# A change to a kernel

A Trainium2 kernel in Tile for eight cores. Each change is traced through the code before it is run; then its result is given, and at the end why.

## The inputs

From the reference program:

~~~python
D_MODEL = 1024
BATCH = 1
SEQ = 1024
DEPTH = 1
A_WIDTH = D_MODEL // 2
A_HEAD = 64
A_HEADS = A_WIDTH // A_HEAD
A_DECAY_RANK = 64
A_ICLR_RANK = 64
A_GATE_RANK = 128
GN_EPS = 64e-5
B_WIDTH = D_MODEL // 2
B_BLOCKS = 8
B_BLOCK = B_WIDTH // B_BLOCKS
CONV_WIDTH = 4
LRU_C = 8.0
IN_COLS = 3 * A_WIDTH + 2 * B_WIDTH + 2 * D_MODEL
N_GROUPS = 4
EXPERTS_PER_GROUP = 8
N_EXPERTS = N_GROUPS * EXPERTS_PER_GROUP
TOP_K = 2
D_EXPERT = 256
EPS = 1e-6
kernel_name = 'hybrid_rwkv7_rglru_hmoe_adaln'
~~~

The reference program's inputs, by name, type and shape, before any split over the cores:

~~~text
x: bfloat16 [1, 1024, 1024]
c: bfloat16 [1, 1024]
w_ada: bfloat16 [1, 1024, 6144]
b_ada: bfloat16 [1, 6144]
g_mix: bfloat16 [1, 1024]
w_in: bfloat16 [1, 1024, 4608]
mu_rkv: bfloat16 [1, 1536]
mu_wag: bfloat16 [1, 3, 1024]
w0: bfloat16 [1, 512]
w1: bfloat16 [1, 1024, 64]
w2: bfloat16 [1, 64, 512]
a0: bfloat16 [1, 512]
a1: bfloat16 [1, 1024, 64]
a2: bfloat16 [1, 64, 512]
g1: bfloat16 [1, 1024, 128]
g2: bfloat16 [1, 128, 512]
k_k: bfloat16 [1, 512]
k_a: bfloat16 [1, 512]
r_k: bfloat16 [1, 8, 64]
lnx_g: bfloat16 [1, 512]
lnx_b: bfloat16 [1, 512]
conv_w: bfloat16 [1, 4, 1, 512]
conv_b: bfloat16 [1, 512]
w_rgate: bfloat16 [1, 8, 64, 64]
b_rgate: bfloat16 [1, 512]
w_igate: bfloat16 [1, 8, 64, 64]
b_igate: bfloat16 [1, 512]
lam: bfloat16 [1, 512]
p_a: bfloat16 [1, 512, 1024]
p_b: bfloat16 [1, 512, 1024]
w_out: bfloat16 [1, 1024, 1024]
g_ffn: bfloat16 [1, 1024]
w_rg: bfloat16 [1, 1024, 4]
b_rg: bfloat16 [1, 4]
w_re: bfloat16 [1, 1024, 32]
b_re: bfloat16 [1, 32]
w1e: bfloat16 [1, 32, 1024, 256]
w3e: bfloat16 [1, 32, 1024, 256]
w2e: bfloat16 [1, 32, 256, 1024]
g_final: bfloat16 [1024]
w_ada_f: bfloat16 [1024, 2048]
b_ada_f: bfloat16 [2048]
~~~

## The kernel

This version passes the check below. Parts that the changes do not touch are left out, as marked.

~~~python
import math
from concourse import mybir
import concourse.bass as bass
from concourse.libnrt import PhysicalAddress
from concourse.replica_groups import get_dma_mask_from_physical, logical_to_physical_core_id
from concourse.kernels.custom_comms.mesh import tile_mesh_alltoall_device, tile_mesh_allgather_device
A = mybir.AluOpType
F = mybir.ActivationFunctionType
BF = mybir.dt.bfloat16
F32 = mybir.dt.float32
I32 = mybir.dt.int32
U32 = mybir.dt.uint32
ALLC = ("core_a", "core_b", "hbm")
G8 = [list(range(8))]
CW = 0.5 * math.exp(-0.5)
OFFS = {'Aak': 0,
 'Arb': 159776,
 'Ark': 161824,
 'Bt': 170016,
 'FT': 184352,
 'Gs': 143360,
 'H8': 88576,
 'Kt': 172064,
 'Lh': 32768,
 'M': 141312,
 'N': 141312,
 'No32': 145408,
 'No64': 147456,
 'Nt': 143360,
 'Pa': 192544,
 'Pb': 163872,
 'Pi': 63584,
 'Pm': 149504,
 'Psi': 145408,
 'Q0': 192544,
 'Q1': 196640,
 'Q2': 163872,
 'Qt0': 194592,
 'Qt1': 198688,
 'Qt2': 143360,
 'R': 28736,
 'Ro': 30816,
 'Sc': 61536,
 'St': 81920,
 'T1': 163872,
 'T1t': 165920,
 'T2': 200736,
 'T3': 165920,
 'T4': 186400,
 'T5': 194592,
 'T5t': 196640,
 'T6t': 165920,
 'Tt2': 141312,
 'Tt3': 184352,
 'Tt4': 188448,
 'Vt': 167968,
 'W': 86528,
 'X': 137216,
 'Y': 151584,
 'Y0': 157728,
 'ar': 133120,
 'av': 186400,
 'b16': 135168,
 'b1hl': 129184,
 'b2row': 36864,
 'b32': 135424,
 'bb': 18464,
 'bias': 211104,
 'blk': 207008,
 'bon': 133120,
 'bq': 188448,
 'brf': 210336,
 'brt': 18464,
 'bt0': 54112,
 'bt1': 54624,
 'bt_': 20512,
 'btmp': 28992,
 'bu0': 54368,
 'bu1': 54880,
 'c4': 44032,
 'ca': 37216,
 'cen': 208032,
 'chl': 174112,
 'csum': 38912,
 'cur': 45088,
 'cv': 210752,
 'cwa': 43008,
 'cws': 50240,
 'cwt': 44288,
 'cwv': 44160,
 'cx': 31808,
 'dg': 76896,
 'dl': 16416,
 'eg': 36864,
 'eid': 38912,
 'eidi': 50304,
 'eps': 211072,
 'ev': 16384,
 'fo0': 38912,
 'fo1': 39936,
 'fs': 102400,
 'fsq': 30720,
 'g1row': 133120,
 'g2row': 32768,
 'g2s': 135808,
 'gat': 153632,
 'gb': 151584,
 'gbn': 141312,
 'gbs': 33184,
 'gc': 36960,
 'ge': 36864,
 'gf': 33152,
 'gg': 135168,
 'gl': 155680,
 'gq': 32896,
 'h2b': 40960,
 'h2t': 32768,
 'hb': 202784,
 'heT0': 49152,
 'heT1': 49664,
 'hhl': 129024,
 'hin': 211200,
 'ho': 24608,
 'id2': 209376,
 'idb': 208864,
 'idf': 206496,
 'idx': 50176,
 'io11': 210944,
 'io128': 207520,
 'io20': 210848,
 'j128': 210496,
 'jofs': 211168,
 'k2': 155680,
 'kf': 16416,
 'kkn': 57440,
 'kt_': 16416,
 'la': 30784,
 'lane': 35968,
 'lg': 16416,
 'lm': 44032,
 'lnb': 143360,
 'lnk': 55392,
 'lp': 57440,
 'lt': 40960,
 'lv': 86016,
 'lw': 53344,
 'lwF': 53344,
 'm01': 133120,
 'm018': 210624,
 'm1g': 55136,
 'm1s': 53600,
 'm1t': 53632,
 'm2g': 210144,
 'm2s': 65536,
 'm2t': 4096,
 'm4': 44288,
 'mNb': 137984,
 'mT32': 138496,
 'mT64': 138752,
 'mTR': 137216,
 'mTb': 138240,
 'mg': 81920,
 'mhalf': 129088,
 'mhl': 90112,
 'minc': 137728,
 'mix': 122880,
 'mk': 126976,
 'mlow': 53600,
 'mod1': 129024,
 'mod2': 143872,
 'mt': 143360,
 'mup': 53856,
 'nid': 81024,
 'oh': 32768,
 'onesb': 209632,
 'onesf': 205984,
 'pab': 32768,
 'rbias': 126976,
 'rcv': 0,
 'rkk': 163872,
 'rs0': 129216,
 'rstd': 129248,
 'rt': 44416,
 'rv': 34816,
 's1': 129152,
 's2row': 38912,
 'sc_': 32768,
 'sdat': 35712,
 'sfrow': 36864,
 'sge': 32896,
 'sh01': 126976,
 'sh10': 83968,
 'shrow': 34816,
 'slot': 33024,
 'sq2': 98304,
 'sqd': 122880,
 'sqk': 53344,
 'sqs': 118784,
 'ss': 129120,
 'ssum': 35712,
 'sv': 2048,
 't8': 44480,
 'ta': 59488,
 'tg': 114688,
 'th0': 47104,
 'th1': 48128,
 'th_c': 37184,
 'thr': 211136,
 'ti': 184352,
 'tile_f': 36000,
 'tl': 31872,
 'tmq0': 61536,
 'tmq1': 16416,
 'tmq2': 2048,
 'toh': 35520,
 'tr': 0,
 'ustr': 209888,
 'v1a': 53344,
 'v1b': 209120,
 'v1t': 208544,
 'v1u': 88064,
 'v2': 81792,
 'v2d': 28736,
 'vals': 35904,
 'vc': 36896,
 'vct': 37152,
 'vid': 211008,
 'w13': 0,
 'w2a': 65536,
 'w2s': 135680,
 'wa1': 32800,
 'wa2': 32800,
 'wgc0': 81920,
 'wgc1': 90112,
 'wgc2': 98304,
 'wgc3': 106496,
 'whi': 66656,
 'win': 61536,
 'wl': 114688,
 'wlo': 71776,
 'wout': 49152,
 'wrf': 204832,
 'wrg': 81536,
 'wrs': 141312,
 'wrt': 22560,
 'x1T': 32768,
 'x1t': 94208,
 'xT': 0,
 'x_sb': 16416,
 'xc': 59488,
 'xc2': 24608,
 'xch': 26656,
 'xg0': 174112,
 'xg1': 176160,
 'xg2': 178208,
 'xg3': 180256,
 'xg4': 182304,
 'xgT0': 38912,
 'xgT1': 40960,
 'xm0': 20512,
 'xm1': 76896,
 'xm2': 114688,
 'xo': 28736,
 'xown': 190496,
 'ya': 88064,
 'yb': 159776,
 'yc': 81920,
 'yrv': 122880,
 'ysd': 137216,
 'ysq': 161824,
 'yt0': 43008,
 'yt1': 45056,
 'zer': 157728}
def input_shard_spec():
    c1 = (None, ALLC)
    return {
        "w0": c1, "a0": c1, "k_k": c1, "k_a": c1, "r_k": (None, ALLC, None), "lnx_g": c1, "lnx_b": c1,
        "conv_w": (None, None, None, ALLC), "conv_b": c1, "b_rgate": c1, "b_igate": c1, "lam": c1,
        "w2": (None, None, ALLC), "a2": (None, None, ALLC), "g2": (None, None, ALLC),
        "w_rgate": (None, ALLC, None, None), "w_igate": (None, ALLC, None, None),
    }
def kernel(tc, ins, outs):
    nc = tc.nc
    V, S, PE, PL, SY = nc.vector, nc.scalar, nc.tensor, nc.gpsimd, nc.sync
    pid = nc.partition_id()
    ins = {k: v[:] for k, v in ins.items()}
    outs = [o[:] for o in outs]
    with tc.sbuf_pool(name="sb", bufs=1) as sb, tc.psum_pool(name="ps", bufs=8) as pp:
        def T(name, shape, dt=F32):
            return sb.tile(shape, dt, name=name, tag=name, offset=OFFS[name])
        ps_n = [0]
        def PS(dt=F32):
            ps_n[0] += 1
            return pp.tile([128, 512 if dt == F32 else 1024], dt, name="ps%d" % ps_n[0], tag="ps")
        H = [slice(0, 64), slice(64, 128)]
        mm = PE.matmul
        with tc.manual_schedule():
            row = lambda ap: ap.flatten().rearrange("(r c) -> r c", c=128)
            off = {}
            def vec_tile(name, src, eng):
                o = 0
                t = T(name, [sum(k for _, k in src), 128], BF)
                for n, k in src:
                    off[n] = (name, o)
                    eng.dma_start(out=t[o:o + k, :], in_=row(ins[n]))
                    o += k
                return t
            vc = vec_tile("vc", [("c", 8)], SY)
            wa1 = T("wa1", [128, 8, 256], BF)
            wada = ins["w_ada"][0].rearrange("(k p) c -> p k c", p=128)
            S.dma_start(out=wa1[:], in_=wada[:, :, bass.ds(pid * 256, 256)])
            x_sb = T("x_sb", [128, 8, 1024], BF)
            def xload(i):
                SY.dma_start(out=x_sb[:, 2 * i:2 * i + 2, :], in_=ins["x"][0, i * 256:(i + 1) * 256, :].rearrange("(a p) d -> p a d", p=128))
            xload(0)
            v1a = vec_tile("v1a", [("g_mix", 8), ("b_ada", 48), ("mu_wag", 24)], SY)
            xload(1)
            m1s = T("m1s", [128, 2])
# ... lines 319 to 321 left out
            def late_loads():
                gate = nc.dram_tensor("gate_m1", [128, 2], F32)
                SY.dma_start(out=gate[:], in_=m1s[:])
                for q in (0, 1):
                    SY.dma_start(out=win[:, :, q, :], in_=wv[:, :, bass.ds(pid * 64 + 512 * q, 64)])
                xload(2)
                xload(3)
                for n, lo, hi in (("w1", 0, 64), ("a1", 64, 128), ("g1", 128, 256)):
                    SY.dma_start(out=wl[:, :, lo:hi], in_=ins[n][0].rearrange("(k p) c -> p k c", p=128))
                for q in (3, 2, 4):
                    SY.dma_start(out=win[:, :, q, :], in_=wv[:, :, bass.ds(pid * 64 + 512 * q, 64)])
            onesf = T("onesf", [128, 128])
            PL.memset(onesf[:], 1.0)
            idf = T("idf", [128, 128])
            PL.affine_select(idf[:], onesf[:], [[-1, 128]], A.is_equal, 0.0, base=0, channel_multiplier=1)
            mhalf = T("mhalf", [128, 8])
            V.memset(mhalf[:], -0.5)
            eps = T("eps", [128, 4])
            V.memset(eps[:, 0:1], 1e-12)
# ... lines 341 to 350 left out
            V.tensor_copy(idb[:], idf[:])
            mk = T("mk", [128, 1024], BF)
            PL.memset(mk[:], 1.0)
            PL.memset(mk[:, 0:1], 0.0)
            pv = PS(BF)
            PE.transpose(pv[:, 0:8], vc[:], idb[0:8, 0:8])
            vct = T("vct", [128, 8])
            V.tensor_copy(vct[:], pv[:, 0:8])
            VCA = lambda n, lo, hi: (v1t if off[n][0] == "v1a" else v1u)[:, off[n][1] + lo:off[n][1] + hi]
            VC = lambda n, j=0: VCA(n, 8 * j, 8 * j + 8)
            th_c = T("th_c", [128, 8])
            S.activation(th_c[:], vct[:], F.Tanh, scale=0.5)
            ca = T("ca", [128, 8])
            V.scalar_tensor_tensor(ca[:], th_c[:], 1.0, vct[:], A.add, A.mult)
            V.tensor_scalar(ca[:], ca[:], 0.5, None, A.mult)
            chl = T("chl", [128, 8, 2], BF)
            V.tensor_copy(chl[:, :, 0], ca[:])
            V.tensor_tensor(chl[:, :, 1], ca[:], chl[:, :, 0], A.subtract)
            def xtrans(i):
                pt = PS(BF)
                for k in range(8):
                    PE.transpose(pt[:, k * 128:(k + 1) * 128], x_sb[:, i, k * 128:(k + 1) * 128], idb[:])
                V.tensor_copy(xT[:, :, 1 + i * 128:1 + (i + 1) * 128], pt[:].rearrange("p (k c) -> p k c", k=8))
            ss = T("ss", [128, 8])
            sqs = T("sqs", [128, 1024])
            sqd = T("sqd", [128, 1024])
            def xsq(i, eng):
                if eng is S:
                    S.activation(sqs[:], x_sb[:, i, :], F.Square, accum_out=ss[:, i:i + 1])
                else:
                    V.scalar_tensor_tensor(sqd[:], x_sb[:, i, :], 1.0, x_sb[:, i, :], A.mult, A.mult, accum_out=ss[:, i:i + 1])
            xsq(0, S)
            xsq(1, S)
# ... lines 384 to 393 left out
            m1g = T("m1g", [128, 8, 2])
            tile_mesh_allgather_device(tc, m1g[:], m1s[:], "R P F -> S P R F", replica_groups=G8)
            late_loads()
            v2 = T("v2", [18, 64], BF)
# ... lines 398 to 410 left out
            for h in H:
                SY.dma_start(out=wrg[h, 0, :], in_=ins["w_rgate"][0, 0])
                SY.dma_start(out=wrg[h, 1, :], in_=ins["w_igate"][0, 0])
            w2s = T("w2s", [128, 64], BF)
            SY.dma_start(out=w2s[0:64, :], in_=ins["w2"][0])
            SY.dma_start(out=w2s[64:128, :], in_=ins["a2"][0])
            g2s = T("g2s", [128, 64], BF)
            SY.dma_start(out=g2s[:], in_=ins["g2"][0])
            v1b = vec_tile("v1b", [("g_ffn", 8), ("g_final", 8), ("b_ada_f", 16)], SY)
            wgc = [T("wgc%d" % b, [128, 8, 512], BF) for b in range(4)]
# ... lines 421 to 429 left out
            mup = T("mup", [128, 64])
            minc = T("minc", [128, 64])
            for h in range(2):
                PL.affine_select(mlow[H[h], :], onesf[H[h], 0:64], [[-1, 64]], A.is_gt, 0.0, base=0, channel_multiplier=1)
                PL.affine_select(mup[H[h], :], onesf[H[h], 0:64], [[1, 64]], A.is_gt, 0.0, base=0, channel_multiplier=-1)
                PL.affine_select(minc[H[h], :], onesf[H[h], 0:64], [[1, 64]], A.is_ge, 0.0, base=0, channel_multiplier=-1)
            b16 = T("b16", [128, 4, 16])
            b32 = T("b32", [128, 2, 32])
            for h in range(2):
                t1 = T("bt%d" % h, [128, 4, 16])
                PL.affine_select(t1[H[h], :, :], onesf[H[h], 0:64].rearrange("p (a b) -> p a b", a=4), [[-16, 4], [0, 16]], A.is_ge, 0.0, base=0, channel_multiplier=1)
                PL.affine_select(b16[H[h], :, :], t1[H[h], :, :], [[16, 4], [0, 16]], A.is_ge, 0.0, base=15, channel_multiplier=-1)
                t2 = T("bu%d" % h, [128, 2, 32])
                PL.affine_select(t2[H[h], :, :], onesf[H[h], 0:64].rearrange("p (a b) -> p a b", a=2), [[-32, 2], [0, 32]], A.is_ge, 0.0, base=0, channel_multiplier=1)
                PL.affine_select(b32[H[h], :, :], t2[H[h], :, :], [[32, 2], [0, 32]], A.is_ge, 0.0, base=31, channel_multiplier=-1)
            b16f = b16[:].rearrange("p a b -> p (a b)")
            b32f = b32[:].rearrange("p a b -> p (a b)")
            mNb = T("mNb", [128, 64])
            mTb = T("mTb", [128, 64])
            mT32 = T("mT32", [128, 64])
            mT64 = T("mT64", [128, 64])
            mTR = T("mTR", [128, 2, 64])
            m01 = T("m01", [128, 8, 64])
            PL.memset(m01[:], 1.0)
            PL.memset(m01[:, :, 0:1], 0.0)
            pv1 = PS(BF)
            PE.transpose(pv1[:, 0:80], v1a[:], idb[0:80, 0:80])
# ... lines 457 to 462 left out
            V.tensor_copy(id2[64:128, :], idf[64:128, 64:128])
            V.scalar_tensor_tensor(mNb[:], mlow[:], -1.0, b16f, A.mult, A.mult)
            V.scalar_tensor_tensor(mTb[:], mup[:], -1.0, b16f, A.mult, A.mult)
            V.scalar_tensor_tensor(mT32[:], mup[:], -1.0, b32f, A.mult, A.mult)
            V.scalar_tensor_tensor(mT64[:], mup[:], -1.0, mT32[:], A.mult, A.subtract)
            V.tensor_tensor(mT32[:], mT32[:], mTb[:], A.subtract)
            V.tensor_scalar(mTR[:, 0, :], mup[:], -1.0, None, A.mult)
            V.tensor_copy(mTR[:, 1, :], minc[:])
            mod1 = T("mod1", [128, 16])
            V.tensor_tensor(mod1[:], m1g[:].rearrange("p r f -> p (r f)"), VCA("b_ada", 0, 16), A.add)
            b1 = mod1[:, 0:8]
            s1 = T("s1", [128, 8])
            V.scalar_tensor_tensor(s1[:], mod1[:, 8:16], 1.0, VC("g_mix"), A.add, A.mult)
            b1hl = T("b1hl", [128, 8, 2], BF)
            V.tensor_copy(b1hl[:, :, 0], b1)
            V.tensor_tensor(b1hl[:, :, 1], b1, b1hl[:, :, 0], A.subtract)
            whi = T("whi", [128, 8, 320], BF)
            wlo = T("wlo", [128, 8, 320], BF)
            def wscale(k, lo, hi):
                wk = win[:, k, lo:hi, :].rearrange("p q c -> p (q c)")
                S.activation(whi[:, k, lo * 64:hi * 64], wk, F.Copy, scale=s1[:, k:k + 1])
                V.scalar_tensor_tensor(wlo[:, k, lo * 64:hi * 64], wk, s1[:, k:k + 1], whi[:, k, lo * 64:hi * 64], A.mult, A.subtract)
            for k in range(4):
                wscale(k, 0, 2)
# ... lines 487 to 490 left out
            def project(q):
                pq = PS()
                n = 0
                for k in range(8):
                    for w in (whi, wlo):
                        for h in range(2):
                            mm(pq[H[h], :], w[:, k, q * 64:(q + 1) * 64], xT[:, k, 1 + h * 512:1 + (h + 1) * 512], start=n == 0, stop=n == 15)
                        n += 1
                return pq
            def evict(q, pq):
                V.tensor_tensor(cur[:, q, 4:516], pq[:], R[:], A.mult)
                S.activation(cur[:, q, 4:516], cur[:, q, 4:516], F.Identity, bias=bias[:, q:q + 1])
                V.tensor_copy(cur[64:128, q, 0:4], cur[0:64, q, 512:516])
# ... lines 504 to 507 left out
            xsq(7, V)
            lwF = T("lwF", [128, 8, 256])
            PL.tensor_copy(lwF[:, :, 0:128], wl[:, :, 0:128])
            PL.tensor_copy(lwF[:, :, 128:256], wl[:, :, 128:256])
            rs0 = T("rs0", [128, 8])
            V.tensor_scalar(rs0[:], ss[:], 1.0 / 1024, 1e-6, A.mult, A.add)
            rstd = T("rstd", [128, 8])
            PL.tensor_tensor(rstd[:], rs0[:], mhalf[:], A.pow)
            for k in range(8):
                wscale(k, 2, 5)
            for i in range(8):
                if i % 2:
                    S.activation(dg[:, 1 + i * 128:1 + (i + 1) * 128], idf[:], F.Copy, scale=rstd[:, i:i + 1])
                else:
                    V.tensor_scalar(dg[:, 1 + i * 128:1 + (i + 1) * 128], idf[:], rstd[:, i:i + 1], None, A.mult)
            pR = PS()
            for i in range(8):
                mm(pR[H[i // 4], (i % 4) * 128:(i % 4 + 1) * 128], onesf[:, 0:64], dg[:, 1 + i * 128:1 + (i + 1) * 128], start=True, stop=True)
            pRo = PS()
            mm(pRo[:, 0:129], onesf[:], dg[:, bass.ds(pid * 128, 129)], start=True, stop=True)
            pq0 = project(0)
            xo = T("xo", [128, 8, 129], BF)
            V.tensor_copy(xo[:], xT[:, :, bass.ds(pid * 128, 129)])
            Ro = T("Ro", [128, 129])
            V.tensor_copy(Ro[:], pRo[:, 0:129])
            ho = T("ho", [128, 8, 129])
            V.tensor_tensor(ho[:], xo[:], Ro[:].unsqueeze(1).to_broadcast([128, 8, 129]), A.mult)
            for k in range(8):
                if k % 2:
                    S.activation(ho[:, k, :], ho[:, k, :], F.Identity, scale=s1[:, k:k + 1], bias=mod1[:, k:k + 1])
                else:
                    V.tensor_scalar(ho[:, k, :], ho[:, k, :], s1[:, k:k + 1], mod1[:, k:k + 1], A.mult, A.add)
            V.tensor_tensor(ho[:, :, 0], ho[:, :, 0], mk[:, bass.ds(pid * 128, 1)].to_broadcast([128, 8]), A.mult)
            dl = T("dl", [128, 8, 128])
            V.tensor_tensor(dl[:], ho[:, :, 0:128], ho[:, :, 1:129], A.subtract)
            xm = [T("xm%d" % j, [128, 8, 128]) for j in range(3)]
            for k in range(8):
                for j in range(2):
                    V.scalar_tensor_tensor(xm[j][:, k, :], dl[:, k, :], VC("mu_wag", j)[:, k:k + 1], ho[:, k, 1:129], A.mult, A.add)
            PL.tensor_tensor(xm[2][:], dl[:], VC("mu_wag", 2).unsqueeze(2).to_broadcast([128, 8, 128]), A.mult)
            PL.tensor_tensor(xm[2][:], xm[2][:], ho[:, :, 1:129], A.add)
            pb = PS()
            for q in range(5):
                for h in range(2):
                    for k in range(8):
                        mm(pb[H[h], 2 * q:2 * q + 2], win[:, k, q, :], b1hl[:, k, :], start=k == 0, stop=k == 7)
            bt = T("btmp", [128, 10])
            V.tensor_copy(bt[:], pb[:, 0:10])
            bias = T("bias", [128, 5])
            bv = bt[:].rearrange("p (a b) -> p a b", b=2)
            V.tensor_tensor(bias[:], bv[:, :, 0], bv[:, :, 1], A.add)
            v2d = T("v2d", [18, 128], BF)
            V.tensor_copy(v2d[:, 0:64], v2[:])
            V.tensor_copy(v2d[:, 64:128], v2[:])
            pv2 = PS(BF)
            PE.transpose(pv2[:, 0:18], v2d[:], idb[0:18, 0:18])
            cv = T("cv", [128, 18])
            V.tensor_copy(cv[:], pv2[:, 0:18])
            CV = lambda n, j=0: cv[:, c2[n] + j:c2[n] + j + 1]
            cx = T("cx", [128, 16])
            V.tensor_scalar(cx[:, 0:3], cv[:, c2["mu"]:c2["mu"] + 3], -1.0, 1.0, A.mult, A.add)
            V.tensor_scalar(cx[:, 3:5], cv[:, c2["w0"]:c2["w0"] + 2], 0.5, None, A.mult)
            V.tensor_scalar(cx[:, 5:6], CV("k_a"), 0.5, None, A.mult)
            V.tensor_scalar(cx[:, 6:7], CV("k_a"), -0.5, 1.0, A.mult, A.add)
            V.tensor_scalar(cx[:, 7:9], cv[:, c2["b_rgate"]:c2["b_rgate"] + 2], 0.5, None, A.mult)
            tl = T("tl", [128, 4])
            V.tensor_scalar(tl[:, 3:4], CV("lam"), -1.0, 0.0, A.mult, A.max)
            R = T("R", [128, 512])
            V.tensor_copy(R[:], pR[:])
            pL = PS()
            for k in range(8):
                for j in range(2):
                    mm(pL[H[j], 0:128], lwF[:, k, H[j]], xm[j][:, k, :], start=k == 0, stop=k == 7)
            for k in range(8):
                mm(pL[:, 128:256], lwF[:, k, 128:256], xm[2][:, k, :], start=k == 0, stop=k == 7)
            pq3 = project(3)
            mix = T("mix", [128, 3, 512])
            rr_, kk_, vv_ = mix[:, 0, :], mix[:, 1, :], mix[:, 2, :]
            def mixq(q):
                tmq = T("tmq%d" % q, [128, 512])
                S.activation(tmq[:], cur[:, q, 4:516], F.Copy, scale=cx[:, q:q + 1])
                V.scalar_tensor_tensor(mix[:, q, :], cur[:, q, 3:515], CV("mu", q), tmq[:], A.mult, A.add)
            evict(1, pq1)
            evict(0, pq0)
            mixq(1)
            mixq(0)
            la = T("la", [128, 2, 128])
            S.activation(la[0:64, 0, :], pL[0:64, 0:128], F.Tanh)
            V.tensor_copy(la[64:128, 0, :], pL[64:128, 0:128])
            S.activation(la[:, 1, :], pL[:, 128:256], F.Tanh, scale=0.5)
            V.tensor_scalar(la[:, 1, :], la[:, 1, :], 0.5, 0.5, A.mult, A.add)
            lp = T("lp", [128, 2, 2, 128], BF)
            V.tensor_copy(lp[:, 0], la[:])
            V.tensor_tensor(lp[:, 1], la[:], lp[:, 0], A.subtract)
            lg = T("lg", [128, 8, 512], BF)
            tile_mesh_allgather_device(tc, lg[:], lp[:].rearrange("p a b c -> p (a b c)"), "R P F -> S P R F", replica_groups=G8)
            lgv = lg[:].rearrange("p r (a b c) -> p r a b c", a=2, b=2)
            sqk = T("sqk", [128, 512])
            S.activation(sqk[:], kk_, F.Square, scale=CV("k_k"))
            S.activation(tl[:, 0:1], CV("lam"), F.Abs)
            S.preload_act_table_set("natural_log_exp_and_others")
            S.activation(tl[:, 1:2], tl[:, 0:1], F.Exp, scale=-1.0)
            S.activation(tl[:, 2:3], tl[:, 1:2], F.Ln, bias=1.0)
            V.tensor_tensor(cx[:, 9:10], tl[:, 2:3], tl[:, 3:4], A.add)
            V.tensor_scalar(cx[:, 9:10], cx[:, 9:10], 4.0, None, A.mult)
            hhl = T("hhl", [128, 2, 8, 128], BF)
            V.tensor_copy(hhl[:, 0], ho[:, :, 1:129])
            V.tensor_tensor(hhl[:, 1], ho[:, :, 1:129], hhl[:, 0], A.subtract)
            pkk = PS()
            mm(pkk[:], blk[:], sqk[:], start=True, stop=True)
            lnk = T("lnk", [128, 512])
            S.activation(lnk[:], pkk[:], F.Ln, bias=eps[:, 0:1])
            S.activation(lnk[:], lnk[:], F.Exp, scale=-0.5)
            S.preload_act_table_set("exp_and_others")
            kkn = T("kkn", [128, 512])
            V.scalar_tensor_tensor(kkn[:], kk_, CV("k_k"), lnk[:], A.mult, A.mult)
            pq2 = project(2)
            evict(3, pq3)
            xc = T("xc", [128, 512])
            xc2 = T("xc2", [128, 512])
            V.tensor_scalar(xc[:], cur[:, 3, 4:516], CV("conv", 3), CV("conv_b"), A.mult, A.add)
            V.scalar_tensor_tensor(xc2[:], cur[:, 3, 3:515], CV("conv", 2), xc[:], A.mult, A.add)
            V.scalar_tensor_tensor(xc[:], cur[:, 3, 2:514], CV("conv", 1), xc2[:], A.mult, A.add)
            V.scalar_tensor_tensor(xc2[:], cur[:, 3, 1:513], CV("conv", 0), xc[:], A.mult, A.add)
            xch = T("xch", [128, 2, 512], BF)
            S.copy(xch[:, 0, :], xc2[:])
            V.tensor_tensor(xch[:, 1, :], xc2[:], xch[:, 0, :], A.subtract)
            tg = T("tg", [128, 16, 128])
            def gate_units():
                for b in range(4):
                    pgt = PS()
                    for j in range(4):
                        n = 0
                        for k in range(8):
                            for l in range(2):
                                mm(pgt[:, j * 128:(j + 1) * 128], wgc[b][:, k, j * 128:(j + 1) * 128], hhl[:, l, k, :], start=n == 0, stop=n == 15)
                                n += 1
                                if n % 4 == 0:
                                    gdone[b] = (pgt, b * 16 + j * 4 + n // 4)
                                    yield
            gdone = {}
            gu = gate_units()
            def fill(n):
                for _ in range(n):
                    next(gu, None)
            def gate_tanh(b):
                S.activation(tg[:, b * 4:b * 4 + 4, :].rearrange("p a t -> p (a t)"), gdone[b][0][:], F.Tanh, scale=0.5)
            pz, pa, pgg = PS(), PS(), PS()
            for h in range(2):
                for l in range(2):
                    rr = slice(h * 4, h * 4 + 4)
                    mm(pz[H[h], :], w2s[0:64, :], lgv[0:64, rr, l, 0, :], start=l == 0, stop=l == 1)
            for h in range(2):
                for l in range(2):
                    rr = slice(h * 4, h * 4 + 4)
                    mm(pa[H[h], :], w2s[64:128, :], lgv[64:128, rr, l, 0, :], start=l == 0, stop=l == 1)
                    mm(pgg[H[h], :], g2s[:], lgv[:, rr, l, 1, :], start=l == 0, stop=l == 1)
            pq4 = project(4)
            lw = T("lw", [128, 8, 64])
            fl = lambda t: t[:].rearrange("p c t -> p (c t)")
            S.activation(fl(lw), pz[:], F.Tanh, scale=0.5, bias=cx[:, 3:4])
            ta = T("ta", [128, 512])
            S.activation(ta[:], pa[:], F.Tanh, scale=0.5, bias=cx[:, 4:5])
            V.tensor_scalar(lw[:], lw[:], 1.0, None, A.add)
            Sc = T("Sc", [128, 8, 64])
            V.tensor_tensor_scan(fl(Sc), m01[:].rearrange("p c t -> p (c t)"), fl(lw), 0.0, A.mult, A.add)
            Pm = T("Pm", [128, 8, 65])
            V.memset(Pm[:, :, 0:1], 1.0)
            Pi = T("Pi", [128, 8, 64])
            S.activation(Pi[:], Sc[:], F.Exp, scale=CW)
            S.activation(Pm[:, :, 1:65], Sc[:], F.Exp, scale=-CW)
            gat = T("gat", [128, 512])
            S.copy(gat[:], pgg[:])
            c8 = lambda ap: ap.rearrange("p (c t) -> p c t", c=8)
            kf = T("kf", [128, 512])
            PL.tensor_scalar(kf[:], ta[:], cx[:, 5:6], cx[:, 6:7], A.mult, A.add)
            k2 = T("k2", [128, 512])
            PL.tensor_tensor(k2[:], kk_, kf[:], A.mult)
            bb = T("bb", [128, 512])
            V.scalar_tensor_tensor(bb[:], ta[:], 1.0, kkn[:], A.add, A.mult)
            bt_ = T("bt_", [128, 8, 64])
            V.scalar_tensor_tensor(bt_[:], c8(bb[:]), 0.5, Pi[:], A.mult, A.mult)
            ar = T("ar", [128, 8, 2, 64])
            V.tensor_tensor(ar[:, :, 0, :], c8(kkn[:]), Pm[:, :, 0:64], A.mult)
            V.tensor_tensor(ar[:, :, 1, :], c8(rr_), Pm[:, :, 1:65], A.mult)
            kt_ = T("kt_", [128, 8, 64])
            V.tensor_tensor(kt_[:], c8(k2[:]), Pi[:], A.mult)
            wrt = T("wrt", [128, 8, 36], BF)
            SY.dma_start(out=wrt[:, :, 0:4], in_=ins["w_rg"][0].rearrange("(k p) c -> p k c", p=128))
            SY.dma_start(out=wrt[:, :, 4:36], in_=ins["w_re"][0].rearrange("(k p) c -> p k c", p=128))
            brt = T("brt", [1, 36], BF)
            SY.dma_start(out=brt[:, 0:4], in_=ins["b_rg"])
            SY.dma_start(out=brt[:, 4:36], in_=ins["b_re"])
            hall = nc.dram_tensor("hall", [1024, 1024], BF)
            ybuf = nc.dram_tensor("ybuf", [1024, 1024], BF)
            zer = T("zer", [128, 1024], BF)
            def prod(width, lhs, rhs):
                nb = (8 * width) // 512
                ts = [PS() for _ in range(nb)]
                per = 512 // width
                for c in range(8):
                    for h in range(2):
                        mm(ts[c // per][H[h], (c % per) * width:(c % per + 1) * width], lhs(c, h), rhs(c, h), start=True, stop=True)
                return ts
            bt_l = lambda c, h: bt_[H[h], c, :]
            kt_l = lambda c, h: kt_[H[h], c, :]
            ar_l = lambda c, h: ar[H[h], c, :, :].rearrange("p a t -> p (a t)")
            a_l = lambda c, h: ar[H[h], c, 0, :]
            idh = lambda c, h: idf[H[h], H[h]]
            nidh = lambda c, h: nid[H[h], H[h]]
            m8 = lambda m: m[:].unsqueeze(1).to_broadcast([128, 8, 64])
            p8 = lambda p: p[:].rearrange("p (c t) -> p c t", c=8)
            sq = lambda t: (lambda c, h: t[H[h], c, :])
            pN = prod(64, a_l, bt_l)[0]
            N = T("N", [128, 8, 64])
            V.tensor_tensor(N[:], p8(pN), m8(mNb), A.mult)
            pTR = prod(128, bt_l, ar_l)
            Nt = T("Nt", [128, 8, 64])
# ... lines 726 to 729 left out
            Ark = T("Ark", [128, 8, 64])
            m4 = lambda m: m[:].unsqueeze(1).to_broadcast([128, 4, 64])
            for b in range(2):
                p4 = pTR[b][:].rearrange("p (c a t) -> p c a t", c=4, a=2)
                V.tensor_tensor(Nt[:, b * 4:b * 4 + 4, :], p4[:, :, 0, :], m4(mTb), A.mult)
                V.tensor_tensor(No32[:, b * 4:b * 4 + 4, :], p4[:, :, 0, :], m4(mT32), A.mult)
                V.tensor_tensor(No64[:, b * 4:b * 4 + 4, :], p4[:, :, 0, :], m4(mT64), A.mult)
                V.tensor_tensor(Arb[:, b * 4:b * 4 + 4, :], p4[:, :, 1, :], m4(minc), A.mult)
            T1 = T("T1", [128, 8, 64])
            T1t = T("T1t", [128, 8, 64])
            V.tensor_tensor(T1[:], N[:], m8(id2), A.add)
            V.tensor_tensor(T1t[:], Nt[:], m8(id2), A.add)
            pKR = prod(128, kt_l, ar_l)
            mneg = mTR[:, 0, :]
            for b in range(2):
                p4 = pKR[b][:].rearrange("p (c a t) -> p c a t", c=4, a=2)
                V.tensor_tensor(Aak[:, b * 4:b * 4 + 4, :], p4[:, :, 0, :], mneg.unsqueeze(1).to_broadcast([128, 4, 64]), A.mult)
                V.tensor_tensor(Ark[:, b * 4:b * 4 + 4, :], p4[:, :, 1, :], m4(minc), A.mult)
            Vt = T("Vt", [128, 8, 64])
            Bt = T("Bt", [128, 8, 64])
            Kt = T("Kt", [128, 8, 64])
            X = T("X", [128, 8, 128])
            v8 = vv_.rearrange("p (c t) -> p c t", c=8)
            S.copy(Bt[:], p8(prod(64, bt_l, idh)[0]))
            S.copy(Kt[:], p8(prod(64, kt_l, idh)[0]))
            S.copy(X[:, :, 0:64], p8(prod(64, a_l, nidh)[0]))
            evict(2, pq2)
            mixq(2)
            V.tensor_tensor(gb[:], pq4[:], R[:], A.mult)
            fill(4)
            S.copy(Vt[:], p8(prod(64, lambda c, h: v8[H[h], c, :], idh)[0]))
            pg = [PS(), PS()]
            for j in range(2):
                for h in range(2):
                    for l in range(2):
                        mm(pg[j][H[h], :], wrg[H[h], j, :], xch[H[h], l, :], start=l == 0, stop=l == 1)
            pm2 = PS()
            for i in range(6):
# ... lines 768 to 774 left out
            PL.memset(zer[:], 0.0)
            SY.dma_start(out=ybuf[:].rearrange("(r p) d -> p r d", p=128), in_=zer[:].unsqueeze(1).to_broadcast([128, 8, 1024]))
            onesb = T("onesb", [128, 128], BF)
            PL.memset(onesb[:], 1.0)
            ustr = T("ustr", [128, 128], BF)
            PL.affine_select(ustr[:], onesb[:], [[1, 128]], A.is_gt, 0.0, base=0, channel_multiplier=-1)
            PL.tensor_tensor(ustr[:], ustr[:], onesb[:], A.subtract)
            thr = T("thr", [128, 7])
            PL.iota(thr[:], [[128, 7]], base=128, channel_multiplier=0, allow_small_or_imprecise_dtypes=True)
# ... lines 784 to 799 left out
            NX = 5
# ... lines 801 to 806 left out
            ti = T("ti", [128, 512])
            S.activation(tr[:], pg[0][:], F.Tanh, scale=0.5, bias=cx[:, 7:8])
            S.activation(ti[:], pg[1][:], F.Tanh, scale=0.5, bias=cx[:, 8:9])
            sv = T("sv", [128, 512])
            V.tensor_scalar(sv[:], tr[:], cx[:, 9:10], cx[:, 9:10], A.mult, A.add)
            V.scalar_tensor_tensor(ti[:], ti[:], 1.0, xc2[:], A.add, A.mult)
            tsv = tr
            S.activation(tsv[:], sv[:], F.Tanh)
            av = T("av", [128, 512])
            S.activation(av[:], sv[:], F.Exp, scale=-1.0)
            bq = T("bq", [128, 512])
            V.tensor_tensor(bq[:], av[:], av[:], A.mult)
# ... lines 819 to 824 left out
            m2g = T("m2g", [128, 8, 6])
            tile_mesh_allgather_device(tc, m2g[:], m2s[:], "R P F -> S P R F", replica_groups=G8)
            fill(4)
            pab = T("pab", [128, 8, 1024], BF)
# ... lines 829 to 834 left out
            for j in range(4):
                SY.dma_start(out=w13[:, j, :, 0:256], in_=ins["w1e"][0][bass.ds(pid + 8 * j, 1)].rearrange("o (k p) f -> p (o k) f", p=128))
                SY.dma_start(out=w13[:, j, :, 256:512], in_=ins["w3e"][0][bass.ds(pid + 8 * j, 1)].rearrange("o (k p) f -> p (o k) f", p=128))
                SY.dma_start(out=w2a[:, j], in_=ins["w2e"][0][bass.ds(pid + 8 * j, 1)].rearrange("o (k p) f -> p (o k) f", p=128))
            xown = T("xown", [128, 1024], BF)
            SY.dma_start(out=xown[:], in_=ins["x"][0, bass.ds(pid * 128, 128), :])
            def tt(name):
                return T(name, [128, 8, 64])
            Q, Qt, Tc, Tt = N, Nt, T1, T1t
            for j in range(4):
# ... lines 845 to 853 left out
                if j == 1:
                    lnb = T("lnb", [128, 512])
                    S.preload_act_table_set("natural_log_exp_and_others")
                    S.activation(lnb[:], bq[:], F.Ln, bias=eps[:, 1:2])
                    S.activation(lnb[:], lnb[:], F.Exp, scale=0.5)
                    V.scalar_tensor_tensor(ti[:], ti[:], 0.5, lnb[:], A.mult, A.mult)
                    hb = T("hb", [128, 512])
# ... lines 861 to 876 left out
            def bcast(name, j0, dt):
                t = T(name, [128, 1024], dt)
                for b in range(2):
                    px = PS()
                    for j in range(4):
                        sel = idb[0:48, j0 + b * 4 + j:j0 + b * 4 + j + 1].to_broadcast([48, 128])
                        mm(px[:, j * 128:(j + 1) * 128], sel, mt[:, 0, :], start=True, stop=dt == BF)
                        if dt == F32:
                            mm(px[:, j * 128:(j + 1) * 128], sel, mt[:, 1, :], start=False, stop=True)
                    S.copy(t[:, b * 512:(b + 1) * 512], px[:])
                return t
            M = T("M", [128, 8, 128])
# ... lines 889 to 895 left out
            FT = tt("FT")
            V.tensor_tensor(FT[:], p8(prod(64, m1_l, sq(Bt))[0]), m8(id2), A.add)
            def prod2(l1, r1, l2, r2):
                p = PS()
                for c in range(8):
                    for h in range(2):
                        o = p[H[h], c * 64:(c + 1) * 64]
                        mm(o, l1(c, h), r1(c, h), start=True, stop=False)
                        mm(o, l2(c, h), r2(c, h), start=False, stop=True)
                return p
# ... lines 906 to 910 left out
            W = tt("W")
# ... lines 912 to 915 left out
            def ysplit(src, dp, h, lo_eng):
                d = ysd[H[dp], h * 4:h * 4 + 4, :, :]
                s4 = src[H[h], :].rearrange("p (r t) -> p r t", r=4)
                S.copy(d[:, :, 0, :], s4)
                if h == dp:
                    V.tensor_tensor(d[:, :, 1, :], s4, d[:, :, 0, :], A.subtract)
                else:
                    f = T("sh%d%d" % (dp, h), [128, 512])
                    S.copy(f[H[dp], :], src[H[h], :])
                    V.tensor_tensor(d[:, :, 1, :], f[H[dp], :].rearrange("p (r t) -> p r t", r=4), d[:, :, 0, :], A.subtract)
# ... lines 926 to 965 left out
            Y = T("Y", [128, 512])
# ... lines 967 to 1164 left out
            def egather(i):
                PL.indirect_dma_start(xgs[i % NX][:], None, hall[:], bass.IndirectOffsetOnAxis(ap=idx[:, i:i + 1], axis=0), bounds_check=1023, oob_is_err=False)
            ew = {}
            scat = []
            def estage_t(i):
                sfx = "%d" % (i % 2)
                xg = xgs[i % NX]
                pt = PS(BF)
                for k in range(8):
                    PE.transpose(pt[:, k * 128:(k + 1) * 128], xg[:, k * 128:(k + 1) * 128], idb[:])
                xgT = T("xgT" + sfx, [128, 1024], BF)
                V.tensor_copy(xgT[:, 0:512], pt[:, 0:512])
                S.copy(xgT[:, 512:1024], pt[:, 512:1024])
                e = slice(i, i + 1) if i < 4 else bass.ds(PE.value_load(eidi[0:1, i - 4:i - 3], min_val=0, max_val=3), 1)
                ew[i] = (xgT, e)
# ... lines 1180 to 1218 left out
            def overflow(lo, hi):
                for i in range(lo, hi):
                    egather(i)
                estage_t(lo)
                for i in range(lo, hi):
                    if i + 1 < hi:
                        estage_t(i + 1)
                    estage_h(i)
                    estage_y(i)
# ... lines 1228 to 1254 left out
            def route(arm):
                r = arm.logical % 8
                ph = lambda q: logical_to_physical_core_id(arm.logical - r + q, arm.node_id_4)
                return r, ph
# ... lines 1259 to 1276 left out
~~~

## The check

Each version is built for the chip and then run in the instruction-level simulator with its race detector on. The run must end, and the outputs must be finite and agree with the reference within bounds. A version can fail by a data race, a semaphore race, a deadlock, NaN or inf, wrong values, a read of memory that it has not written, or a refusal by the build. The simulator fills memory that was never written with NaN and refuses most reads of bytes that still belong to an earlier tile. Tile gives a tile its slot at its first write; tiles of one tag take their slots in the order in which the code first writes them, while other ready work may be reordered; a deadlock over slots is found when the kernel is built.

## Change 1, to the kernel above

~~~diff
--- before.py
+++ after.py
@@ -532,25 +532,38 @@
             V.tensor_copy(Ro[:], pRo[:, 0:129])
             ho = T("ho", [128, 8, 129])
             V.tensor_tensor(ho[:], xo[:], Ro[:].unsqueeze(1).to_broadcast([128, 8, 129]), A.mult)
-            for k in range(8):
-                if k % 2:
+            for k in (0, 1, 2, 3, 4, 5, 6, 7):
+                if k in (1, 3, 5):
                     S.activation(ho[:, k, :], ho[:, k, :], F.Identity, scale=s1[:, k:k + 1], bias=mod1[:, k:k + 1])
                 else:
                     V.tensor_scalar(ho[:, k, :], ho[:, k, :], s1[:, k:k + 1], mod1[:, k:k + 1], A.mult, A.add)
-            V.tensor_tensor(ho[:, :, 0], ho[:, :, 0], mk[:, bass.ds(pid * 128, 1)].to_broadcast([128, 8]), A.mult)
             dl = T("dl", [128, 8, 128])
-            V.tensor_tensor(dl[:], ho[:, :, 0:128], ho[:, :, 1:129], A.subtract)
             xm = [T("xm%d" % j, [128, 8, 128]) for j in range(3)]
-            for k in range(8):
-                for j in range(2):
-                    V.scalar_tensor_tensor(xm[j][:, k, :], dl[:, k, :], VC("mu_wag", j)[:, k:k + 1], ho[:, k, 1:129], A.mult, A.add)
-            PL.tensor_tensor(xm[2][:], dl[:], VC("mu_wag", 2).unsqueeze(2).to_broadcast([128, 8, 128]), A.mult)
-            PL.tensor_tensor(xm[2][:], xm[2][:], ho[:, :, 1:129], A.add)
+            K2 = [slice(0, 4), slice(4, 8)]
+            for kk in K2:
+                V.tensor_tensor(ho[:, kk, 0], ho[:, kk, 0], mk[:, bass.ds(pid * 128, 1)].to_broadcast([128, 4]), A.mult)
+                V.tensor_tensor(dl[:, kk, :], ho[:, kk, 0:128], ho[:, kk, 1:129], A.subtract)
+            for j, kr in ((0, range(0, 4)), (0, range(4, 8)), (2, range(4, 8))):
+                for k in kr:
+                    S.activation(xm[j][:, k, :], dl[:, k, :], F.Copy, scale=VC("mu_wag", j)[:, k:k + 1])
+            PL.tensor_tensor(xm[2][:, 0:4, :], dl[:, 0:4, :], VCA("mu_wag", 16, 20).unsqueeze(2).to_broadcast([128, 4, 128]), A.mult)
+            for kk in K2:
+                for k in range(kk.start, kk.stop):
+                    V.scalar_tensor_tensor(xm[1][:, k, :], dl[:, k, :], VC("mu_wag", 1)[:, k:k + 1], ho[:, k, 1:129], A.mult, A.add)
+                V.tensor_tensor(xm[0][:, kk, :], xm[0][:, kk, :], ho[:, kk, 1:129], A.add)
+                PL.tensor_tensor(xm[2][:, kk, :], xm[2][:, kk, :], ho[:, kk, 1:129], A.add)
             pb = PS()
             for q in range(5):
                 for h in range(2):
                     for k in range(8):
                         mm(pb[H[h], 2 * q:2 * q + 2], win[:, k, q, :], b1hl[:, k, :], start=k == 0, stop=k == 7)
+            pL, pG_ = PS(), PS()
+            for kk in K2:
+                for j in (1, 0):
+                    for k in range(kk.start, kk.stop):
+                        mm(pL[H[j], 0:128], lwF[:, k, H[j]], xm[j][:, k, :], start=k == 0, stop=k == 7)
+                for k in range(kk.start, kk.stop):
+                    mm(pG_[:, 0:128], lwF[:, k, 128:256], xm[2][:, k, :], start=k == 0, stop=k == 7)
             bt = T("btmp", [128, 10])
             V.tensor_copy(bt[:], pb[:, 0:10])
             bias = T("bias", [128, 5])
@@ -561,6 +574,21 @@
             V.tensor_copy(v2d[:, 64:128], v2[:])
             pv2 = PS(BF)
             PE.transpose(pv2[:, 0:18], v2d[:], idb[0:18, 0:18])
+            R = T("R", [128, 512])
+            V.tensor_copy(R[:], pR[:])
+            la = T("la", [128, 2, 128])
+            lp = T("lp", [128, 2, 2, 128], BF)
+            S.activation(la[0:64, 0, :], pL[0:64, 0:128], F.Tanh)
+            V.tensor_copy(la[64:128, 0, :], pL[64:128, 0:128])
+            V.tensor_copy(lp[:, 0, 0], la[:, 0])
+            V.tensor_tensor(lp[:, 1, 0], la[:, 0], lp[:, 0, 0], A.subtract)
+            S.activation(la[:, 1, :], pG_[:, 0:128], F.Tanh, scale=0.5)
+            V.tensor_scalar(la[:, 1, :], la[:, 1, :], 0.5, 0.5, A.mult, A.add)
+            V.tensor_copy(lp[:, 0, 1], la[:, 1])
+            V.tensor_tensor(lp[:, 1, 1], la[:, 1], lp[:, 0, 1], A.subtract)
+            lg = T("lg", [128, 8, 512], BF)
+            tile_mesh_allgather_device(tc, lg[:], lp[:].rearrange("p a b c -> p (a b c)"), "R P F -> S P R F", replica_groups=G8)
+            lgv = lg[:].rearrange("p r (a b c) -> p r a b c", a=2, b=2)
             cv = T("cv", [128, 18])
             V.tensor_copy(cv[:], pv2[:, 0:18])
             CV = lambda n, j=0: cv[:, c2[n] + j:c2[n] + j + 1]
@@ -572,14 +600,6 @@
             V.tensor_scalar(cx[:, 7:9], cv[:, c2["b_rgate"]:c2["b_rgate"] + 2], 0.5, None, A.mult)
             tl = T("tl", [128, 4])
             V.tensor_scalar(tl[:, 3:4], CV("lam"), -1.0, 0.0, A.mult, A.max)
-            R = T("R", [128, 512])
-            V.tensor_copy(R[:], pR[:])
-            pL = PS()
-            for k in range(8):
-                for j in range(2):
-                    mm(pL[H[j], 0:128], lwF[:, k, H[j]], xm[j][:, k, :], start=k == 0, stop=k == 7)
-            for k in range(8):
-                mm(pL[:, 128:256], lwF[:, k, 128:256], xm[2][:, k, :], start=k == 0, stop=k == 7)
             pq3 = project(3)
             mix = T("mix", [128, 3, 512])
             rr_, kk_, vv_ = mix[:, 0, :], mix[:, 1, :], mix[:, 2, :]
@@ -591,17 +611,6 @@
             evict(0, pq0)
             mixq(1)
             mixq(0)
-            la = T("la", [128, 2, 128])
-            S.activation(la[0:64, 0, :], pL[0:64, 0:128], F.Tanh)
-            V.tensor_copy(la[64:128, 0, :], pL[64:128, 0:128])
-            S.activation(la[:, 1, :], pL[:, 128:256], F.Tanh, scale=0.5)
-            V.tensor_scalar(la[:, 1, :], la[:, 1, :], 0.5, 0.5, A.mult, A.add)
-            lp = T("lp", [128, 2, 2, 128], BF)
-            V.tensor_copy(lp[:, 0], la[:])
-            V.tensor_tensor(lp[:, 1], la[:], lp[:, 0], A.subtract)
-            lg = T("lg", [128, 8, 512], BF)
-            tile_mesh_allgather_device(tc, lg[:], lp[:].rearrange("p a b c -> p (a b c)"), "R P F -> S P R F", replica_groups=G8)
-            lgv = lg[:].rearrange("p r (a b c) -> p r a b c", a=2, b=2)
             sqk = T("sqk", [128, 512])
             S.activation(sqk[:], kk_, F.Square, scale=CV("k_k"))
             S.activation(tl[:, 0:1], CV("lam"), F.Abs)
@@ -610,9 +619,6 @@
             S.activation(tl[:, 2:3], tl[:, 1:2], F.Ln, bias=1.0)
             V.tensor_tensor(cx[:, 9:10], tl[:, 2:3], tl[:, 3:4], A.add)
             V.tensor_scalar(cx[:, 9:10], cx[:, 9:10], 4.0, None, A.mult)
-            hhl = T("hhl", [128, 2, 8, 128], BF)
-            V.tensor_copy(hhl[:, 0], ho[:, :, 1:129])
-            V.tensor_tensor(hhl[:, 1], ho[:, :, 1:129], hhl[:, 0], A.subtract)
             pkk = PS()
             mm(pkk[:], blk[:], sqk[:], start=True, stop=True)
             lnk = T("lnk", [128, 512])
@@ -631,7 +637,6 @@
             V.scalar_tensor_tensor(xc2[:], cur[:, 3, 1:513], CV("conv", 0), xc[:], A.mult, A.add)
             xch = T("xch", [128, 2, 512], BF)
             S.copy(xch[:, 0, :], xc2[:])
-            V.tensor_tensor(xch[:, 1, :], xc2[:], xch[:, 0, :], A.subtract)
             tg = T("tg", [128, 16, 128])
             def gate_units():
                 for b in range(4):
@@ -692,6 +697,7 @@
             V.tensor_tensor(ar[:, :, 1, :], c8(rr_), Pm[:, :, 1:65], A.mult)
             kt_ = T("kt_", [128, 8, 64])
             V.tensor_tensor(kt_[:], c8(k2[:]), Pi[:], A.mult)
+            V.tensor_tensor(xch[:, 1, :], xc2[:], xch[:, 0, :], A.subtract)
             wrt = T("wrt", [128, 8, 36], BF)
             SY.dma_start(out=wrt[:, :, 0:4], in_=ins["w_rg"][0].rearrange("(k p) c -> p k c", p=128))
             SY.dma_start(out=wrt[:, :, 4:36], in_=ins["w_re"][0].rearrange("(k p) c -> p k c", p=128))
@@ -749,6 +755,9 @@
             Bt = T("Bt", [128, 8, 64])
             Kt = T("Kt", [128, 8, 64])
             X = T("X", [128, 8, 128])
+            hhl = T("hhl", [128, 2, 8, 128], BF)
+            V.tensor_copy(hhl[:, 0], ho[:, :, 1:129])
+            V.tensor_tensor(hhl[:, 1], ho[:, :, 1:129], hhl[:, 0], A.subtract)
             v8 = vv_.rearrange("p (c t) -> p c t", c=8)
             S.copy(Bt[:], p8(prod(64, bt_l, idh)[0]))
             S.copy(Kt[:], p8(prod(64, kt_l, idh)[0]))
~~~

### Trace

1. The hunks in order:
 - Hunk 1a: the `ho` affine is reassigned (k=7 moves from S to V). The `mk` mask and `dl` are cut into two k halves.
 - Hunk 1b: `xm[0]` and half of `xm[2]` become S scale plus add. `pL` moves up, and its second half goes to a new PSUM tile `pG_`.
 - Hunk 2: `R`, `la`, `lp`, `lg` and the allgather move up, before `cv`. `lp` is filled in four pieces.
 - Hunks 3 and 4: the old copies of those blocks go.
 - Hunk 5: the `hhl` block goes from before `pkk`.
 - Hunks 6 and 7: the low half of `xch` moves from after `S.copy(xch[:, 0, :], xc2[:])` to after `kt_`.
 - Hunk 8: `hhl` is now written after `X = T(...)`, before `S.copy(Bt[:], ...)`.
 - `OFFS` is untouched.

2. Split `ho`/`dl`/`xm`. S handles k=1,3,5 and V handles 0,2,4,6,7, so every k is written once. For kk=0:4 the mask covers `[128, 4]` and `dl[:, 0:4]` reads columns 0:128 and 1:129 after it. For kk=4:8 it is the same. `xm[0]` gets k=0..3 and 4..7 from S as dl·mu, then V adds `ho`, giving dl·mu+ho as before. `xm[2]` gets 4..7 from S and 0..3 from PL. `VCA("mu_wag", 16, 20)` is the first half of `VC("mu_wag", 2)`, columns 16..24, so the index agrees. `xm[1]` keeps its formula over all eight k. All operands are SBUF, which PL may read. The cross-engine waits (S write, PL add) are Tile's tracked dependencies. This part gives the same values.

3. Matmuls. `pL` is written in H[1] then H[0], k=0..3, then k=4..7, with start at k=0 and stop at k=7. Does the start on H[0] clear H[1]'s bits? The Trainium skill's PSUM page says that a start clears the bank on the quadrants the matmul writes. H[0] is quadrants 0-1 and H[1] is 2-3, so the two open groups are independent. `pG_` is a separate tile in its own bank, with one group over 128 partitions. Its interleaving with `pL` is harmless. First trip k=0 starts, middle k=4 adds, last k=7 stops.

4. Spaces of the moved-up tiles, in bytes.
 - `R` is 28736..30784. It covers `v2d` (28736..28992) and `btmp` (28992..29032). `bias` reads `btmp`, and `PE.transpose(pv2[:, 0:18], v2d[:], ...)` reads `v2d`, both ahead of R's copy. `xo` (to 30800) was last read for `ho`.
 - `la` is 30784..31808, over `Ro` (30816..31332), also last read for `ho`, and up to the start of `cx` at 31808.
 - `lp` is 57440..58464, inside `lwF` (53344..61536). Every matmul that reads `lwF` stands earlier in the code, so the release of `lwF` precedes.
 - `lg` is 16416..24608, over `dl` (16416..20512) and `xm0` (20512..24608). The last readers are the V/S/PL operations and the `pL` matmuls, all earlier. It ends exactly where `ho` starts, at 24608.

 The moved-up tiles therefore have no later reader of what they cover.

5. `lp` content. `lp[:, 0, 0]` and `lp[:, 1, 0]` are the high and low parts of `la[:, 0]`. `lp[:, 0, 1]` and `lp[:, 1, 1]` are those of `la[:, 1]`. The old form `lp[:, 0]` over `la[:]` had the same layout (l, then a). `la[0:64, 0]` and `la[64:128, 0]` are both written before the copy. `lgv[..., l, 0, :]` still matches.

6. PSUM slots, `bufs=8`. `evict(1, pq1)` reads `pq1` after `project(3)`, but the call that makes `pq1` is among the left-out lines. The printed tiles are `pR`, `pRo`, `pq0`, `pb`, `pL`, `pG_`, `pv2`, with `pq1` as an eighth if it is still live. At `pq3`, `pRo` was read into `Ro`, `pb` into `bt`, and `pR` into `R`. Three slots can thus be free without any later instruction. If slots come from the free pool, `pq3` gets one. A strict rotation would have `pq3` ask for the oldest, but the printed lines do not establish that.

7. `xch` low half moved. `xch[:, 1, :]` reads `xc2` and `xch[:, 0, :]`, and its reader is the `pg` matmul loop after `fill(4)`. The new place after `kt_` precedes that. `xc2` (24608..26656) is still needed by `V.scalar_tensor_tensor(ti[:], ti[:], 1.0, xc2[:], ...)`, so it is live throughout. No printed tile between covers it: `bt_` is 20512..22560, `wrt` starts at 22560 and takes 8·36·2=576 bytes, to 23136. This closes.

8. `hhl` moved. Its own space is 129024..133120, ending at `ar` (133120). It covers `mod1`, `mhalf`, `ss`, `s1`, `b1hl`, `rs0` and `rstd`, all read earlier. Its first reader is `gate_units`, first run by the `fill(4)` after `mixq(2)`, which follows the new block. The destination is in order.

9. The source of `hhl`: is `ho` still there? `'ho': 24608`, `[128, 8, 129]` F32 = 8·129·4 = 4128 bytes, so 24608..28736. `'xc2': 24608`, 2048 bytes, so 24608..26656. `'xch': 26656`, 2·512·2 = 2048 bytes, so 26656..28704. Both lie inside `ho`. `xc2` is first written by `V.scalar_tensor_tensor(xc2[:], cur[:, 3, 3:515], CV("conv", 2), ...)`, after `evict(3, pq3)`. Before the change, `hhl` read `ho` before `pkk`, ahead of that. Now `V.tensor_copy(hhl[:, 0], ho[:, :, 1:129])` and the subtract come well after it, on the same engine V.

10. What that makes. `xc2` gets its place at its first write, and that needs `ho` released, with every accessor of `ho` done. Two accessors are the moved `hhl` operations. They stand later in V's stream, and the body is under `tc.manual_schedule()`, so V keeps the written order; the Trainium skill's TensorE page also gives VectorE's queue as strict FIFO. The `xc2` write therefore waits for `hhl`, and `hhl` is behind the `xc2` write. `xch` on S waits on the same release. No schedule breaks the cycle, and no printed line gives `ho` another place or copies it.

11. Weighing. Steps 2 to 5 and 7 leave the values sound, and step 6 is at worst another wait of the same kind. Step 9 is certain from the offsets. The forecast is a slot cycle between `ho` and `xc2`, expected when the kernel is built. Less likely, the overlap is let through and surfaces as a read of `ho` bytes that belong to another tile.

Verdict before the run: it deadlocks (chance of passing: 3 in 100).

### Result

The version deadlocked.

~~~text
concourse.bass_interp.DeadlockException: Deadlock detected!
Tile tmq1_743 (needed by I-744, InstActivation from kernel.py::608) is waiting for a slot of tag 'tmq1' (without tag= or offset=, a tile's tag is its name) of pool 'sb' (bufs=1); live tiles on the bytes of that tag's free slots: lg_686.
Tile wrt_886 (needed by I-887, InstDMACopy from kernel.py::702) is waiting for a slot of tag 'wrt' (without tag= or offset=, a tile's tag is its name) of pool 'sb' (bufs=1); live tiles on the bytes of that tag's free slots: lg_686.
If tiles on the same bytes must be live at the same time, give one of them other bytes, for example with offset= or a larger ring window.
Core 0, ins I-745, InstTensorScalarPtr from kernel.py::609 deadlocked waiting for instruction I-744, InstActivation from kernel.py::608 to complete in instruction I-745
Core 0, ins I-747, InstActivation from kernel.py::608 deadlocked waiting for instruction I-744, InstActivation from kernel.py::608 to start in instruction I-747
Core 0, ins I-748, InstTensorScalarPtr from kernel.py::609 deadlocked waiting for instruction I-747, InstActivation from kernel.py::608 to complete in instruction I-748
Core 0, ins I-748, InstTensorScalarPtr from kernel.py::609 deadlocked waiting for instruction I-745, InstTensorScalarPtr from kernel.py::609 to start in instruction I-748
Core 0, ins I-750, InstActivation from kernel.py::615 deadlocked waiting for instruction I-745, InstTensorScalarPtr from kernel.py::609 to complete in instruction I-750
Core 0, ins I-750, InstActivation from kernel.py::615 deadlocked waiting for instruction I-747, InstActivation from kernel.py::608 to start in instruction I-750
Core 0, ins I-751, InstActivation from kernel.py::616 deadlocked waiting for instruction I-750, InstActivation from kernel.py::615 to start in instruction I-751
Core 0, ins I-752, InstLoadActFuncSet from kernel.py::617 deadlocked waiting for instruction I-751, InstActivation from kernel.py::616 to start in instruction I-752
[cut]
~~~

## Trying a fix

I-744 (line 608) is the tmq1 activation in mixq(1). tmq1 occupies 16416..18464; lg_686 occupies 16416..24608. Hunk 2 writes lg before mixq(1), but lg's readers, the pz/pa/pgg matmuls, follow pkk on PE. pkk needs sqk, whose Square (I-750, line 615) needs I-745 (line 609), which needs I-744: a cycle. wrt_886 (I-887, line 702) merely waits for lg. The message is cut. A repair can supply tmq1 bytes outside lg, keeping the early gather. 63584..65632 is free: win's last readers are the pb matmuls, tmq0 ends at 63584, and Pi comes later. The same slip is step 9's: xc2 and xch lie on ho, which the moved hhl block still reads. With xc2 and xch on ho's bytes, that block must precede xc2's first write; immediately before xc2 keeps it behind pkk.

~~~diff
--- before.py
+++ after.py
@@ -211,5 +211,5 @@
  'tl': 31872,
  'tmq0': 61536,
- 'tmq1': 16416,
+ 'tmq1': 63584,
  'tmq2': 2048,
  'toh': 35520,
@@ -631,4 +631,7 @@
             evict(3, pq3)
             xc = T("xc", [128, 512])
+            hhl = T("hhl", [128, 2, 8, 128], BF)
+            V.tensor_copy(hhl[:, 0], ho[:, :, 1:129])
+            V.tensor_tensor(hhl[:, 1], ho[:, :, 1:129], hhl[:, 0], A.subtract)
             xc2 = T("xc2", [128, 512])
             V.tensor_scalar(xc[:], cur[:, 3, 4:516], CV("conv", 3), CV("conv_b"), A.mult, A.add)
@@ -756,7 +759,4 @@
             Kt = T("Kt", [128, 8, 64])
             X = T("X", [128, 8, 128])
-            hhl = T("hhl", [128, 2, 8, 128], BF)
-            V.tensor_copy(hhl[:, 0], ho[:, :, 1:129])
-            V.tensor_tensor(hhl[:, 1], ho[:, :, 1:129], hhl[:, 0], A.subtract)
             v8 = vv_.rearrange("p (c t) -> p c t", c=8)
             S.copy(Bt[:], p8(prod(64, bt_l, idh)[0]))
~~~

tmq1 now waits only for win, as tmq0 does, and is dead before Pi's first write. No other printed tile uses lg's bytes before its matmul readers. With hhl written before xc2, ho is released before xc2 and xch claim its bytes. m2s starts at 65536, inside tmq1's new range, but it likewise overlaps Pi and is gathered later. The main remaining risks are PSUM slots with the added pG_ and an unseen overlap; both weigh little. Chance of passing: 88 in 100.

The patched version passed the check.

The run confirms that the two cures together pass; it tests neither the move of `tmq1` nor that of `hhl` alone, and the patched version was not run on a chip. The early gather of `lg` stays. Given up is the late place of `hhl` after `X`: on V its two operations stand ahead of the first write of `xc2` again. "63584..65632 is free" rests partly on left-out lines, among them the writes of `wout` and `m2s`.

## Why change 1 failed

Two tiles on the same bytes cannot be live together: the later one's first write waits for every accessor of the earlier one, so it must not stand ahead of one of those accessors in a chain of waits. The message states one part of this: tiles that must be live at the same time need different bytes. After the change `tmq1`, on the bytes of `lg`, stood in such a place, and so did `xc2`, on the bytes of `ho`.

Before the change both pairs kept it. `mixq(1)` stood ahead of the gather, so `tmq1` was finished before `lg` claimed its bytes, and `hhl` was written before `pkk`, so `ho` had no reader left when `xc2` was first written.

The second pair never shows in a message, since V stops in `mixq(1)`. By the offsets and V's written order it is a cycle of its own; the passing run agrees with that but does not isolate it.

On a chip. The build stops while the instructions are being ordered, so no program exists and nothing reaches a chip.

On a chip. The build stops while the instructions are being ordered, so no program exists and nothing reaches a chip.

The trace in hindsight. The outcome was right, but the message shows another cause than steps 9 and 10: those blame `ho` and `xc2`.

Step 4 decided it wrongly. It compared `lg` with `dl` and `xm0`, earlier tenants, and ended "have no later reader of what they cover"; it never tested the later tenant `tmq1`.

Step 11 forecasts only the cycle between `ho` and `xc2`, and so misses the one between `lg` and `tmq1` that the message reports.

Step 6's "Three slots" undercounts: `pL`, `pG_` and `pv2` are also read before `pq3`, making six. It also leaned on left-out lines for `pq1`.

To carry over. When a tile's first write moves earlier in a kernel with fixed offsets, compare its bytes with every tile now written between that point and its last reader, not only with the tiles it replaces. When a read moves later, do the same for its source. Outside an If, loop or block, an overlap found this way deadlocks only if some access of the tile that holds the bytes waits, for example through data, another tile's bytes or the order on an engine, for the other tile's first write; otherwise it only makes that write wait.
